# A change to a kernel

A Trainium2 kernel in raw Bass. Each change is traced through the code before it is run; then its result is given, and at the end why.

## The inputs

From the reference program:

~~~python
D_MODEL = 1024
BATCH = 1
SEQ = 2048
DEPTH = 1
DEC_BATCH = 8
DEC_SEQ = 4
PAST_LEN = 16384
PAGE_SIZE = 128
S5_WIDTH = D_MODEL // 2
S5_GROUP = 16
S5_GROUPS = S5_WIDTH // S5_GROUP
S5_STATE = 64
GLA_HEADS = 4
GLA_KEY_WIDTH = D_MODEL // 4
GLA_VAL_WIDTH = D_MODEL // 2
GLA_DK = GLA_KEY_WIDTH // GLA_HEADS
GLA_DV = GLA_VAL_WIDTH // GLA_HEADS
GLA_GATE_RANK = 16
GLA_TAU = 16.0
GLA_CHUNK = 64
D_FF = 4 * D_MODEL
EPS = 1e-6
OFF_U = 0
OFF_Q = OFF_U + S5_WIDTH
OFF_K = OFF_Q + GLA_KEY_WIDTH
OFF_V = OFF_K + GLA_KEY_WIDTH
OFF_R = OFF_V + GLA_VAL_WIDTH
OFF_A = OFF_R + GLA_VAL_WIDTH
OFF_GS = OFF_A + GLA_GATE_RANK
OFF_GG = OFF_GS + D_MODEL
IN_WIDTH = OFF_GG + D_MODEL
kernel_name = "s5_gla_gated_hybrid_step"
_drawn_inputs = setup_inputs
def setup_inputs(seed: int = 0) -> dict:
    key = jax.random.key(seed)
    ks = jax.random.split(key, 32)
    f32 = jnp.float32
    nrm = lambda i, shape, scale: jax.random.normal(ks[i], shape, f32) * scale
    n_idx = jnp.arange(S5_STATE, dtype=f32)[None, :]
    return {
        "x_prompt": nrm(0, (BATCH, SEQ, D_MODEL), 1.0),
        "x_sample": nrm(1, (DEC_BATCH, DEC_SEQ, D_MODEL), 1.0),
        "state_s5_re": nrm(2, (DEC_BATCH, S5_GROUPS, S5_STATE), 1.0),
        "state_s5_im": nrm(3, (DEC_BATCH, S5_GROUPS, S5_STATE), 1.0),
        "state_gla": nrm(4, (DEC_BATCH, GLA_HEADS, GLA_DK, GLA_DV), 0.5),
        "g_mix": 1.0 + nrm(5, (D_MODEL,), 0.02),
        "w_in": nrm(6, (D_MODEL, IN_WIDTH), D_MODEL ** -0.5),
        "lam_re": -0.5 + nrm(7, (S5_GROUPS, S5_STATE), 0.01),
        "lam_im": jnp.pi * n_idx + nrm(8, (S5_GROUPS, S5_STATE), 0.01),
        "log_dt": jax.random.uniform(ks[9], (S5_GROUPS,), f32, math.log(1e-3), math.log(1e-1)),
        "b_re": nrm(10, (S5_GROUPS, S5_STATE, S5_GROUP), (2.0 * S5_GROUP) ** -0.5),
        "b_im": nrm(11, (S5_GROUPS, S5_STATE, S5_GROUP), (2.0 * S5_GROUP) ** -0.5),
        "c_re": nrm(12, (S5_GROUPS, S5_GROUP, S5_STATE), (2.0 * S5_STATE) ** -0.5),
        "c_im": nrm(13, (S5_GROUPS, S5_GROUP, S5_STATE), (2.0 * S5_STATE) ** -0.5),
        "d_skip": nrm(14, (S5_GROUPS, S5_GROUP), 1.0),
        "w_s5_glu": nrm(15, (S5_WIDTH, S5_WIDTH), S5_WIDTH ** -0.5),
        "w_gate_up": nrm(16, (GLA_GATE_RANK, GLA_KEY_WIDTH), GLA_GATE_RANK ** -0.5),
        "b_gate": nrm(17, (GLA_KEY_WIDTH,), 0.01),
        "g_gla_norm": 1.0 + nrm(18, (GLA_DV,), 0.02),
        "w_s5_br": nrm(19, (S5_WIDTH, D_MODEL), S5_WIDTH ** -0.5),
        "w_gla_br": nrm(20, (GLA_VAL_WIDTH, D_MODEL), GLA_VAL_WIDTH ** -0.5),
        "w_out": nrm(21, (D_MODEL, D_MODEL), D_MODEL ** -0.5),
        "g_ffn": 1.0 + nrm(22, (D_MODEL,), 0.02),
        "w_ff1": nrm(23, (D_MODEL, D_FF), D_MODEL ** -0.5),
        "w_ff2": nrm(24, (D_FF, D_MODEL), D_FF ** -0.5),
        "g_final": 1.0 + nrm(25, (D_MODEL,), 0.02),
    }
def setup_inputs(seed=0):
    import zlib
    import numpy as np
    out = dict(_drawn_inputs(seed))
    spreads = {}
    factors = {'lam_re': 4.161, 'b_gate': 8.0, 'g_gla_norm': 8.0, 'g_ffn': 3.249, 'g_final': 2.777}
    for name, (base, spread) in spreads.items():
        noise = np.random.default_rng([zlib.crc32(name.encode()), seed]).standard_normal(out[name].shape)
        drawn = base * np.exp(spread * noise) if base else spread * noise
        out[name] = jnp.asarray(drawn.astype(out[name].dtype))
    for name, factor in factors.items():
        out[name] = (out[name] * factor).astype(out[name].dtype)
    return out
~~~

## The kernel

This version passes the check below. Parts that the changes do not touch are left out, as marked.

~~~python
from contextlib import ExitStack
import concourse.bass as bass
import numpy as np
from concourse import mybir
F32 = mybir.dt.float32
F32R = mybir.dt.float32r
U8 = mybir.dt.uint8
ALU = mybir.AluOpType
ACT = mybir.ActivationFunctionType
P = 128
D_MODEL = 1024
SEQ = 2048
# ... lines 13 to 20 left out
HALVES = 2
# ... lines 22 to 34 left out
WB = 4 * P
RING = 4
RAW = 2
J = 8
# ... lines 39 to 41 left out
UC = [NC, NC + 2 * QS]
# ... lines 43 to 65 left out
HALF_ITERS = IT_FF
FF_GROUPS = D_FF // (4 * P)
ITERS = HALF_ITERS + 4 * FF_GROUPS
MIXER_BLOCKS = HALF_ITERS * RING
PASSES = 3
HALF_TOKENS = [348, 348, 344]
SB = 348
QUADS = 2 * FF_GROUPS
STEPS7 = 7
ITEMS = ([("up", 0), ("up", 1), ("up", 2), ("down", 0, 0), ("down", 0, 1)]
         + [item for g in range(1, FF_GROUPS)
            for item in ([("up", q) for q in (2 * g + 1, 2 * g + 2) if q < QUADS] + [("down", g, 0), ("down", g, 1)])])
PASS_BLOCKS = len(ITEMS) * STEPS7
assert PASS_BLOCKS == 224
LEFT_COLS = NT[0] + NT[1] - 2 * HALF_TOKENS[0]
X_FROM = [None, 0, 2 * HALF_TOKENS[1]]
ORDER = [1, 5, 6, 2, 7, 3, 4]
# ... lines 83 to 94 left out
JOB_AT = {"k": (IT_A * RING + 12, 2, 2), "u": (IT_A * RING, 2, 2), "v": (IT_A * RING + 16, 2, 2),
          "gs": (IT_M1 * RING, 3, 2), "bs": (IT_M1 * RING + 2, 3, 1), "r": (IT_R * RING, 2, 2),
          "gg": (IT_M2 * RING, 3, 2), "bg": (IT_M2 * RING + 2, 3, 1), "glu": (IT_GLU * RING, 1, 1)}
def stored_blocks(job):
    at, step, n = JOB_AT[job[0]]
    return [at + step * job[1] + x for x in range(n)]
# ... lines 101 to 107 left out
assert len(LOADS) == MIXER_BLOCKS and sorted(LOADS) == list(range(IT_FF * RING))
HALF_BLOCKS = MIXER_BLOCKS
# ... lines 110 to 143 left out
SIDE = [A_O, A_M]
# ... lines 145 to 177 left out
NORM_BLOCKS = ([BLK[0], BLK[1], BLK[0], BLK[1]] + [[(0, n), (n, n)] for n in HALF_TOKENS])
# ... lines 179 to 203 left out
def hid_lo(q, v):
    return SLOT_LO[q % 3] + SB * BLOCK_AT[v]
def hid_hi(q, v):
    return SLOT_HI[q % 3] + SB * BLOCK_AT[v]
def item_at(p, item):
    return p * PASS_BLOCKS + ITEMS.index(item) * STEPS7
def up_count(p, q):
    return p * QUADS + q
def down_count(p, g, d):
    return (p * FF_GROUPS + g) * 2 + d
def dve_reads(p, item):
    n = p * (4 * QUADS + 28 * FF_GROUPS)
# ... lines 216 to 221 stand in the diff
SUM_STAGES = 6
SUM_BATCH = 4
SUM_DMAS = 8 * 2 * FF_GROUPS
Y_TILES = [0, 4, 1, 5, 2, 6, 3, 7]
# ... lines 226 to 231 left out
W_LANDED = [HALVES * MIXER_BLOCKS // RAW if s < RAW else 0 for s in range(RING)]
# ... lines 233 to 247 left out
def build(nc, xT, wpack, wa, wgu_d, vec_d, ident_d, masks_d, dmask_d, s5small, b_d, c_d, cbd_d, dcol_d,
# ... lines 249 to 256 left out
    s_up = nc.dram_tensor("up_sums", (QUADS, 4, P, WB), F32, kind="Internal").ap()
    s_down = nc.dram_tensor("down_sums", (FF_GROUPS, 4, 4, P, WB // 2), F32, kind="Internal").ap()
    with ExitStack() as ctx:
# ... lines 260 to 263 left out
        fa, ra = regions("f", F32), regions("r", F32R)
# ... lines 265 to 268 left out
        w_raw = sb("w_raw", [P, RAW, WB])
        w_hi = sb("w_hi", [P, RING, WB], F32R)
        w_lo = sb("w_lo", [P, RING, WB], F32R)
# ... lines 272 to 286 left out
        zero = sb("zero", [P, 1])
# ... lines 288 to 293 left out
        w_split = [sem(f"w_split{s}") for s in range(RING)]
# ... lines 295 to 339 left out
        w_high, x_made = sem("w_high"), sem("x_made")
# ... lines 341 to 344 left out
        relu_ready, sq_done, mixed_ready = sem("relu_ready"), sem("sq_done"), sem("mixed_ready")
        v_high, v_low = sem("v_high"), sem("v_low")
# ... lines 347 to 351 left out
        def rt(half, at, k=0):
            return tile(ra, half, at, k)
        def hf(half, at, k=0):
            return tile(ra, half, at, k).bitcast(F32)
        def fv(at, n):
            return fa[:, at:at + n]
# ... lines 358 to 412 left out
        def some(arena, at, count, n):
            return arena[:, at:at + count * SB].rearrange("p (z c) -> p z c", c=SB)[:, :, 0:n]
# ... lines 415 to 422 left out
        def plan_banks():
# ... lines 424 to 427 left out
            def take(key, sem_, count):
# ... lines 429 to 431 left out
                last[b] = sem_, count
# ... lines 433 to 462 left out
        def _(sp):
# ... lines 464 to 510 left out
            for half in range(HALVES):
                for i in range(IT_FF * RING):
# ... lines 513 to 516 left out
                    if g >= RAW:
                        sp.wait_ge(w_split[(g - RAW) % RING], (g - RAW) // RING + 1)
                    sp.dma_start(w_raw[:, g % RAW, :], wpack[LOADS[i]]).then_inc(w_landed[g % RAW], 16)
            def ffn_load(p, f):
                item, v = ITEMS[(f % PASS_BLOCKS) // STEPS7], ORDER[f % STEPS7]
                if f >= RING:
                    sp.wait_ge(w_split[f % RING], (HALVES * MIXER_BLOCKS + f) // RING)
                elif f < RAW:
                    g = HALVES * MIXER_BLOCKS - RAW + f
                    sp.wait_ge(w_split[g % RING], g // RING + 1)
                else:
                    sp.wait_ge(split_ready, SP_ALL + SP_MG + 1)
                if item[0] == "up":
# ... lines 530 to 536 left out
            def next_tokens(p, v):
                n = HALF_TOKENS[p + 1]
                sp.wait_ge(*ffn_used(item_at(p, ("up", QUADS - 1)) + ORDER.index(v)))
# ... lines 540 to 544 left out
            def next_root(p):
                n = 2 * HALF_TOKENS[p + 1]
                sp.wait_ge(pairs_read, dve_reads(p, ("up", QUADS - 1)) + 4)
                sp.wait_ge(root_stored, 32)
                sp.dma_start(fv(F_ROOT[p + 1], n), root_dram[:, X_FROM[p + 1]:X_FROM[p + 1] + n]).then_inc(root_back, 16)
            def output_store(p, i):
                m = Y_TILES[i]
                sp.wait_ge(y_ready, p * KT_D + i + 1)
                sp.dma_start(yT[1 - p, :, m * N:m * N + 2 * HALF_TOKENS[p]], x_both(p, m)).then_inc(tile_stored[m], 16)
            def residual_back(p, i):
                m, n = Y_TILES[i], 2 * HALF_TOKENS[p + 1]
                sp.wait_ge(tile_stored[m], 16 * (p + 2))
                sp.dma_start(x_both(p + 1, m), x1_dram[m, :, X_FROM[p + 1]:X_FROM[p + 1] + n]).then_inc(x_landed[m], 16)
            for p in range(PASSES):
                for f in range(p * PASS_BLOCKS, (p + 1) * PASS_BLOCKS):
                    if f == 1:
                        sp.wait_ge(sums_made, 16 * SUM_DMAS)
                    if p + 1 < PASSES:
                        last_up = item_at(p, ("up", QUADS - 1))
                        if f == last_up + 9:
# ... lines 565 to 568 left out
                        elif f == last_up + 12:
                            next_tokens(p, 2)
                        elif f == last_up + 13:
                            next_tokens(p, 7)
                        elif f == last_up + 14:
                            next_tokens(p, 3)
                        elif f == last_up + 17:
                            next_root(p)
                    if p:
                        i = f - (item_at(p, ("up", 1)) + SCALE_FROM + 10)
# ... lines 579 to 584 left out
            n = HALF_TOKENS[p]
            for b, t in enumerate((1, 0)):
                for i in range(KT_D // 2):
# ... lines 588 to 591 left out
                    first = 2 * HALF_TOKENS[0]
# ... lines 593 to 600 left out
        def _(pool):
            pool.memset(zero[:, :], 0.0)
            pool.drain()
            def split(g):
                s, rw = g % RING, w_raw[:, g % RAW, :]
# ... lines 606 to 613 stand in the diff
                down, g = unit % 2, unit // 2
                def blocks(v):
                    return (down_blocks(g, v) if down else up_blocks(g, v)).rearrange("j p n -> p j n")
                def sums(x):
                    return (s_down[g, x] if down else s_up[2 * g:2 * g + 2, x]).rearrange("j p n -> p j n")
# ... lines 619 to 646 left out
            for g in range(HALVES * MIXER_BLOCKS):
                if g == 1:
                    pool.wait_ge(ssum_ready, 1)
                split(g)
                while g >= 8 and done < SUM_DMAS and done < (g - 8) * SUM_DMAS // 176:
                    sum_step(done)
                    done += 1
# ... lines 654 to 660 stand in the diff
        def _(pe):
            def set_free(half, s, stage, n):
                pe.wait_ge(set_read[s], set_count(half, s, stage, n))
            def three(out, wh, wl, h, l, first, last, more=False):
# ... lines 665 to 672 left out
            def product(half, s, blocks, hi, lo):
                for n, (place, it) in enumerate(blocks):
                    pe.wait_ge(w_split[place], it + 1)
                    for q in range(4):
                        last = tiles_of(half, s, 4 * n + q, 4 * len(blocks), w_hi[:, place, q * P:(q + 1) * P],
                                        w_lo[:, place, q * P:(q + 1) * P], hi, lo)
                    last.then_inc(w_used[place], 1)
            def dense(half, job, b, x, hi, lo, part=None):
# ... lines 681 to 688 left out
                if b == 0:
                    pe.wait_ge(w_split[place], use)
                for q in range(4):
                    k = 4 * x + q
                    if part is not None:
                        pe.wait_ge(split_ready, half * SP_ALL + part + k + 1)
                    last = three(out, w_hi[:, place, q * P:(q + 1) * P], w_lo[:, place, q * P:(q + 1) * P],
# ... lines 696 to 717 left out
            def first_pair(half, stage, it, split, hi, lo, between=None):
# ... lines 719 to 721 left out
                for n in range(2):
                    if alone and n == 0:
                        for s in range(2):
                            if s:
                                set_free(half, s, stage, 0)
                            pe.wait_ge(w_split[2 * s], it + 1)
                            for k in range(4):
                                pe.wait_ge(split_ready, half * SP_ALL + split + k + 1)
                                last = tiles_of(half, s, k, KT_D, w_hi[:, 2 * s, k * P:(k + 1) * P],
# ... lines 731 to 735 left out
                    for s in range(2):
                        pe.wait_ge(w_split[2 * s + n], it + 1)
                    for q in range(4):
                        k = 4 * n + q
                        if half == 0 and split == SP_X and k == 0:
                            for b, (c0, cn) in enumerate(BLK[0]):
                                pe.wait_ge(split_ready if b else first_split, 1)
                                for s in range(2):
                                    three(ps[:, 3 * s + b, 0:cn], w_hi[:, 2 * s, 0:P], w_lo[:, 2 * s, 0:P],
# ... lines 745 to 747 left out
                        for s in range(2):
                            place = 2 * s + n
                            last = tiles_of(half, s, k, KT_D, w_hi[:, place, q * P:(q + 1) * P],
# ... lines 751 to 920 left out
            def output_columns(half, n):
# ... lines 922 to 927 left out
                else:
                    h, part = n // 2, n % 2
                    for x in range(4):
                        at = v_chunk(half, 4 * part + x) + h * DV
                        last = pe.transpose(ps[:, n % 2, x * C:(x + 1) * C], fv(at, DV), ident[:, :])
                last.then_inc(ocols_done, 1)
            def norm_parts(p, v, k):
                if p:
                    return NORM_BASE[p] + 2 * ORDER.index(v) + k // 2 + 1
# ... lines 937 to 941 left out
            def up_product(p, item, j):
                q, v, n, f = item[1], ORDER[j], HALF_TOKENS[p], item_at(p, item) + j
                use = up_count(p, q)
# ... lines 945 to 957 left out
                pe.wait_ge(w_split[s], (HALVES * MIXER_BLOCKS + f) // RING + 1)
                for k in range(4):
                    if q == 0:
                        pe.wait_ge(n_low, norm_parts(p, v, k))
                    last = three(out, w_hi[:, s, k * P:(k + 1) * P], w_lo[:, s, k * P:(k + 1) * P],
                                 ra[:, norm_hi(k, v):norm_hi(k, v) + n], ra[:, norm_lo(k, v):norm_lo(k, v) + n],
                                 k == 0 and v in (1, 5, 2), k == 3, more=v not in (1, 5, 2))
                last.then_inc(w_used[s], 1)
            def down_product(p, item, j):
                (g, d), v, n, f = item[1:], ORDER[j], HALF_TOKENS[p], item_at(p, item) + j
                s, reads = f % RING, dve_reads(p, item)
# ... lines 969 to 975 stand in the diff
                        bank_free((p, item, z, name))
                    elif v == 6:
                        pe.wait_ge(pairs_read, reads + 1 + z)
                    elif v == 7:
# ... lines 980 to 984 left out
                    for y in range(2):
                        w = (2 * z + y) * P
                        q = 2 * g + y
                        last = three(out, w_hi[:, s, w:w + P], w_lo[:, s, w:w + P],
                                     ra[:, hid_hi(q, v):hid_hi(q, v) + n], ra[:, hid_lo(q, v):hid_lo(q, v) + n],
# ... lines 990 to 1000 left out
            def end_sums():
                n = HALF_TOKENS[2]
# ... lines 1003 to 1009 left out
            def feed_forward():
                for p in range(PASSES):
                    for item in ITEMS:
                        for j in range(STEPS7):
                            if item[0] == "up":
# ... lines 1015 to 1036 left out
            def low_rank(half):
                set_free(half, 0, "gate", 0)
                pe.wait_ge(wa_split, half + 1)
                for k in range(KT_D):
                    at = SIDE[half] + S_WH + k * RANK_W
                    both, high = ra[:, at:at + RANK_W], ra[:, at:at + RANK]
# ... lines 1043 to 1160 left out
        def _(act):
# ... lines 1162 to 1226 left out
            def u_tile(half, m):
                at, uc = SIDE[half] + S_UP[m % 2], UC[half]
                up = fv(at, J * uc).rearrange("p (j c) -> p j c", j=J)
# ... lines 1230 to 1539 left out
            def weight_high(f):
                s = f % RING
                act.wait_ge(w_landed[s], 16 * (W_LANDED[s] + f // RING + 1))
                act.wait_ge(w_used[s], (HALVES * MIXER_BLOCKS + f) // RING)
                act.activation(w_hi[:, s, :], raw(s), ACT.Copy).then_inc(w_high, 1)
            def first_high(k, part):
                if part == 0:
                    act.wait_ge(n_mixed, 4 + 3 * k + 1)
                    act.activation(some(ra, norm_hi(k, 3), 3, SB), some(fa, norm_lo(k, 3), 3, SB), ACT.Copy).then_inc(n_high, 1)
                elif part == 1:
                    act.wait_ge(n_mixed, 4 + 3 * k + 2)
                    act.activation(some(ra, norm_hi(k, 2), 2, SB), some(fa, norm_lo(k, 2), 2, SB), ACT.Copy).then_inc(n_high, 1)
                else:
# ... lines 1553 to 1555 left out
                    act.activation(some(ra, norm_hi(k, 4), 1, SB), some(fa, norm_lo(k, 4), 1, SB), ACT.Copy).then_inc(n_high, 1)
            def second_out():
                for m in range(KT_D):
# ... lines 1559 to 1568 left out
                    if m < 4:
                        act.wait_ge(n_full, 2 * m + 2)
                        act.activation(ra[:, norm_hi(k, 1):norm_hi(k, 1) + SB], fv(norm_lo(k, 1), SB), ACT.Copy
# ... lines 1572 to 1575 left out
                        x1_square(1, m)
                    first_high(k, 0)
                    if m == KT_D - 1:
                        x1_square(1, m)
                        return
                    first_high(k, 1)
                    first_high(k, 2)
                    if m == KT_D - 2:
                        weight_high(0)
                        weight_high(1)
            def first_copy(p, item, j):
                use = up_count(p, item[1])
                x, name, reads = ((0, "a", 1), (2, "c", 2), (1, "a", 3))[j]
                if use:
                    before = p, item
                    if item[1]:
                        before = p, ITEMS[max(i for i in range(ITEMS.index(item)) if ITEMS[i][0] == "up")]
                    else:
                        before = p - 1, ("up", QUADS - 1)
                    act.wait_ge(pairs_read, dve_reads(*before) + reads)
                n = HALF_TOKENS[p]
                act.activation(fv(F_T[x], n), ps[:, BANK[p, item, 0, name], 0:n], ACT.Copy).then_inc(first_copied, 1)
            def square(p, q, v):
                n, x = HALF_TOKENS[p], (1, 3, 7, 2).index(v)
                if v == 2:
                    act.wait_ge(pairs_read, dve_reads(p, ("up", q)) + 4)
                else:
                    act.wait_ge(relu_ready, 3 * up_count(p, q) + x + 1)
                act.activation(fv(hid_lo(q, v), n), fv(hid_lo(q, v), n), ACT.Square).then_inc(sq_done, 1)
            def hidden_high(p, q, part):
                n, use = HALF_TOKENS[p], up_count(p, q)
                if part == 0:
                    act.wait_ge(sq_done, 4 * use + 2)
                else:
                    act.wait_ge(mixed_ready, 4 * use + part + 1)
                if part == 2:
                    act.wait_ge(sq_done, 4 * use + 4)
                v, count = ((1, 2), (5, 2), (2, 2), (4, 1))[part]
                act.activation(some(ra, hid_hi(q, v), count, n), some(fa, hid_lo(q, v), count, n), ACT.Copy
                               ).then_inc(v_high, 1)
            def token_scale(p, v, ks):
                n = HALF_TOKENS[p]
# ... lines 1618 to 1622 left out
            def token_high(p, v, b):
                n = HALF_TOKENS[p]
                if v in (1, 3, 2):
                    act.wait_ge(n_full, FULL_BASE[p] + {1: 4, 3: 12, 2: 16}[v])
                if v in (5, 6, 4, 7):
                    act.wait_ge(n_mixed, T_BASE[p] + 2 * (5, 6, 4, 7).index(v) + b + 1)
                act.activation(norm_pair(ra, True, v, b, n), norm_pair(fa, False, v, b, n), ACT.Copy).then_inc(n_high, 1)
            def prepare(p, i):
                if 1 <= i <= 8:
                    token_scale(p, (1, 7, 3, 2)[(i - 1) // 2], (0, 1) if i % 2 else (2, 3))
                elif i == 9:
                    token_high(p, 1, 0)
                    token_high(p, 1, 1)
                elif i in (10, 11):
                    token_high(p, 5, i - 10)
                elif i in (12, 13):
                    token_high(p, 6, i - 12)
                elif i in (14, 15):
                    token_high(p, 2, i - 14)
                elif i in (16, 17, 18):
                    for b in range(2):
                        token_high(p, (7, 3, 4)[i - 16], b)
            def y_square(p, i):
                if i < 4:
                    act.wait_ge(pairs_read, dve_reads(p, ("down", FF_GROUPS - 1, 1)))
                else:
                    act.wait_ge(pairs_read, dve_reads(p + 1, ITEMS[0]))
                if i >= 2:
                    act.wait_ge(sq_used, 6 * (p + HALVES) + i - 1)
                act.activation(fv(F_SQ if i else F_TOTAL, 2 * HALF_TOKENS[p]), x_both(p, Y_TILES[i]), ACT.Square
                               ).then_inc(sq_ready, 1)
            def end_square(t, low):
                p, n = PASSES - 1, HALF_TOKENS[PASSES - 1]
                tensor, start = fa.find(F_X)
                src = tensor[:, 0:KT_D * W].rearrange("p (m c) -> p m c", c=W)[:, (6 if low else 2):(8 if low else 4),
                                                                            t * n:(t + 1) * n]
                act.activation(some(fa, END_SQ[t] + (2 * SB if low else 0), 2, n), src, ACT.Square).then_inc(sq_ready, 1)
            def feed_forward():
                ending, last_up = ("down", FF_GROUPS - 1), ("up", QUADS - 1)
# ... lines 1662 to 1668 stand in the diff
                            if item[0] == "up":
                                if j < 3:
                                    first_copy(p, item, j)
                                if j == 1 and p == 0 and q == 0:
                                    first_high(3, 1)
# ... lines 1674 to 1687 left out
                                if item == last_up and j == 5:
                                    square(p, q, 7)
                                    hidden_high(p, q, 0)
                                elif item == last_up and j == 6:
                                    square(p, q, 2)
                                    hidden_high(p, q, 1)
                            if f + RING < PASSES * PASS_BLOCKS:
                                weight_high(f + RING)
                            if item[0] == "up" and j == 6:
                                if item == last_up:
                                    hidden_high(p, q, 2)
                                    hidden_high(p, q, 3)
                                else:
# ... lines 1701 to 1708 stand in the diff
                                i = 7 * item[2] + j
                                prepare(p + 1, i)
                                if i in (10, 11, 13):
                                    y_square(p, (10, 11, 13).index(i))
                            elif p and item == ITEMS[0]:
                                prepare(p, 14 + j)
                                if j >= 5:
                                    y_square(p - 1, j - 2)
                            elif p and item == ITEMS[1] and j < 3:
                                y_square(p - 1, 5 + j)
                            elif item == (*ending, 1):
# ... lines 1720 to 1729 left out
                n = HALF_TOKENS[PASSES - 1]
# ... lines 1731 to 1817 left out
        def _(dve):
            def tt(out, a, b, op):
                return dve.tensor_tensor(out, a, b, op)
# ... lines 1821 to 1827 left out
            def low_part(half, n, full, hi, lo):
                dve.wait_ge(hi_ready, half * SP_ALL + n + 1)
                tt(lo, full, hi, ALU.subtract).then_inc(split_ready, 1)
# ... lines 1831 to 1933 left out
            def s5_tables():
# ... lines 1935 to 1958 left out
                tt(q_im, q_im, tmp, ALU.subtract).then_inc(tables_ready, 1)
# ... lines 1960 to 1979 left out
                for half_t in range(2):
                    t0, n = 8 * half_t, 8
                    part = [P, n, J, S5_GROUP]
# ... lines 1983 to 2208 left out
            def times_r(half, n):
# ... lines 2210 to 2217 left out
                h, part = n // 2, n % 2
# ... lines 2219 to 2258 left out
            def branches(half):
# ... lines 2260 to 2279 left out
                def merge_low_block(m, b):
# ... lines 2281 to 2283 left out
                    last = tt(lo[:, c0:c0 + cn], y[:, c0:c0 + cn], hi[:, c0:c0 + cn], ALU.subtract)
# ... lines 2285 to 2311 left out
                before = None
                for m in range(KT_D):
                    dve.wait_ge(gs_ready, half * KT_D + m + 1)
                    for b in range(NB[half]):
                        s5_block(m, b)
                        dve.drain()
                        if before:
                            add_block(*before)
                        before = m, b
# ... lines 2321 to 2325 left out
                add_block(*before)
# ... lines 2327 to 2353 left out
            def negated(out, a, b):
                return dve.scalar_tensor_tensor(out, a, -1.0, b, ALU.mult, ALU.subtract)
            def second_out():
                for m in range(KT_D):
# ... lines 2358 to 2360 left out
                    lo = {v: fv(norm_lo(k, v), SB) for v in ORDER}
                    dve.wait_ge(n_full, 2 * m + 2)
                    if m < 4:
                        tt(lo[5], lo[1], lo[7], ALU.subtract).then_inc(n_mixed, 1)
                        dve.wait_ge(n_high, m + 1)
                        dve.wait_ge(n_mixed, m + 1)
                        tt(ra[:, norm_lo(k, 1):norm_lo(k, 1) + SB], lo[1],
                           ra[:, norm_hi(k, 1):norm_hi(k, 1) + SB].bitcast(F32), ALU.subtract
# ... lines 2369 to 2371 left out
                    tt(lo[7], lo[3], lo[7], ALU.subtract).then_inc(n_mixed, 1)
# ... lines 2373 to 2376 left out
                    for v, count, part in ((3, 3, 1), (2, 2, 2), (4, 1, 3)):
                        dve.wait_ge(n_high, 4 + 3 * k + part)
                        dve.wait_ge(n_mixed, 4 + 3 * k + (2 if part == 1 else 3))
                        tt(some(ra, norm_lo(k, v), count, SB), some(fa, norm_lo(k, v), count, SB),
                           some(ra, norm_hi(k, v), count, SB).bitcast(F32), ALU.subtract).then_inc(n_low, 1)
                        if part == (1 if m == KT_D - 1 else 3):
                            x1_add(1, m)
            def up_sum(p, item, out, t, name):
                n, q = HALF_TOKENS[p], item[1]
                tt(fv(hid_lo(q, out), n), fv(F_T[t], n), ps[:, BANK[p, item, 0, name], 0:n], ALU.add).then_inc(pairs_read, 1)
# ... lines 2387 to 2391 left out
            def relu(p, q, v, op, t):
                h = fv(hid_lo(q, v), HALF_TOKENS[p])
                dve.scalar_tensor_tensor(h, h, 0.0, root_of(p, t), op, ALU.mult).then_inc(relu_ready, 1)
            def last_relu(p, item):
                n = HALF_TOKENS[p]
                dve.scalar_tensor_tensor(fv(hid_lo(item[1], 2), n), ps[:, BANK[p, item, 0, "a"], 0:n], 0.0, root_of(p, 0),
                                         ALU.min, ALU.mult).then_inc(pairs_read, 1)
            def hidden_mix(p, q, v):
                n = HALF_TOKENS[p]
                lo = {x: fv(hid_lo(q, x), n) for x in ORDER}
                if v == 5:
                    dve.wait_ge(sq_done, 4 * up_count(p, q) + 3)
                    last = tt(lo[5], lo[1], lo[7], ALU.subtract)
                elif v == 7:
                    last = tt(lo[7], lo[3], lo[7], ALU.subtract)
                elif v == 6:
                    dve.drain()
                    last = negated(lo[6], lo[5], lo[3])
                else:
                    dve.wait_ge(sq_done, 4 * up_count(p, q) + 4)
# ... lines 2412 to 2424 stand in the diff
                    up_sum(p, item, 1, 0, "b")
                    if not first:
                        if q == 0:
                            root_wait(p)
                        dve.drain()
# ... lines 2430 to 2433 left out
                        dve.drain()
                        relu(p, q, 3, ALU.min, 1)
                elif j == 5:
                    up_sum(p, item, 7, 1, "c")
                    if not first:
# ... lines 2439 to 2448 stand in the diff
                        dve.drain()
                    last_relu(p, item)
                    if first:
                        relu(p, q, 1, ALU.max, 0)
# ... lines 2453 to 2465 stand in the diff
                t = 0 if v in (1, 2, 4) else 1
                low = v in (5, 7, 4)
                for z in range(2):
                    m = 2 * d + z + (4 if low else 0)
                    if z:
                        dve.wait_ge(*ffn_used(item_at(p, item) + j))
                    else:
                        dve.wait_ge(x_made, STEPS7 * down_count(p, g, d) + j + 1)
# ... lines 2474 to 2476 left out
                    tt(x, x, ps[:, BANK[p, item, z, name], 0:n], ALU.subtract if low else ALU.add).then_inc(pairs_read, 1)
            def token_mix(p, v, b):
                n = HALF_TOKENS[p]
                lo = {x: norm_pair(fa, False, x, b, n) for x in ORDER}
                if v == 5:
                    dve.wait_ge(n_full, FULL_BASE[p] + 8)
                    last = tt(lo[5], lo[1], lo[7], ALU.subtract)
# ... lines 2484 to 2489 left out
                else:
                    last = tt(lo[7], lo[3], lo[7], ALU.subtract)
                last.then_inc(n_mixed, 1)
            def token_low(p, v, b):
                n = HALF_TOKENS[p]
                dve.wait_ge(n_high, NORM_BASE[p] + 2 * ORDER.index(v) + b + 1)
                dve.wait_ge(n_mixed, T_BASE[p] + {1: 0, 5: 2, 6: 4, 2: 4, 7: 6, 3: 6, 4: 4}[v] + b + 1)
                tt(norm_pair(ra, False, v, b, n), norm_pair(fa, False, v, b, n), norm_pair(ra, True, v, b, n).bitcast(F32),
                   ALU.subtract).then_inc(n_low, 1)
            def prepare(p, i):
                if i in (5, 6):
                    token_mix(p, 5, i - 5)
                elif i in (7, 8):
                    if i == 7:
                        dve.drain()
                    token_mix(p, 6, i - 7)
                elif i in (9, 10):
                    token_low(p, 1, i - 9)
                elif i in (11, 12):
                    token_low(p, 5, i - 11)
                elif i == 13:
                    dve.drain()
                    token_mix(p, 4, 0)
                    token_mix(p, 4, 1)
                elif i == 14:
                    token_low(p, 6, 0)
                    token_low(p, 6, 1)
                elif i == 15:
                    token_low(p, 2, 0)
                    token_low(p, 2, 1)
                    token_mix(p, 7, 0)
                elif i == 16:
                    token_mix(p, 7, 1)
                    token_low(p, 7, 0)
                    token_low(p, 7, 1)
                elif i in (17, 18):
                    for b in range(2):
                        token_low(p, (3, 4)[i - 17], b)
            def y_add(p, i):
                total, square = fv(F_TOTAL, 2 * HALF_TOKENS[p]), fv(F_SQ, 2 * HALF_TOKENS[p])
# ... lines 2530 to 2532 left out
            def y_scale(p, i):
                m, n = Y_TILES[i], 2 * HALF_TOKENS[p]
# ... lines 2535 to 2538 left out
            def end_sum(b, t):
                n = HALF_TOKENS[PASSES - 1]
                dve.wait_ge(sq_ready, KT_D * N_Y[PASSES - 1] + 4 + 3 + b)
                dve.drain()
                u = some(fa, END_SQ[t], 2, n)
                tt(u, u, some(fa, END_SQ[t] + 2 * SB, 2, n), ALU.add).then_inc(ssum_ready, 1)
            def end_scale(b, t):
                p, n = PASSES - 1, HALF_TOKENS[PASSES - 1]
# ... lines 2547 to 2550 left out
                                                    ALU.mult, ALU.mult)
                    if m % 2:
                        last.then_inc(y_ready, 1)
            def feed_forward():
# ... lines 2555 to 2579 stand in the diff
                                if i >= 12:
                                    y_add(p, i - 11)
                            elif p and item == ITEMS[0] and j >= 5:
                                y_add(p - 1, j - 2)
                            elif p and item == ITEMS[1]:
# ... lines 2585 to 2588 left out
                            elif p and item == ITEMS[2]:
                                if j + STEPS7 - SCALE_FROM < KT_D:
                                    y_scale(p - 1, j + STEPS7 - SCALE_FROM)
                            elif item == (*ending, 1) and j in (1, 2, 3):
# ... lines 2593 to 2601 left out
            for half in range(HALVES):
                if half == 0:
# ... lines 2604 to 2613 left out
                    for b, (c0, cn) in enumerate(BLK[0]):
                        dve.wait_ge(hi_ready if b else first_hi, 1)
                        tt(x_lo[:, c0:c0 + cn], x[:, c0:c0 + cn], x_hi[:, c0:c0 + cn], ALU.subtract
# ... lines 2617 to 2637 left out
                parts = ra[:, wa_h:wa_h + KT_D * RANK_W].rearrange("p (k n) -> p k n", k=KT_D)
                dve.tensor_copy(parts[:, :, 0:RANK_LO], full[:, :, 0:RANK_LO])
                dve.drain()
                tt(parts[:, :, RANK_LO:RANK_W], full[:, :, 0:RANK], parts[:, :, 0:RANK].bitcast(F32), ALU.subtract
                   ).then_inc(wa_split, 1)
                for at in S_UP if half else ():
                    up = fv(SIDE[half] + at, J * UC[half]).rearrange("p (j c) -> p j c", j=J)
                    dve.memset(up[:, DEC_SEQ:J, NC:NC + QS], 0.0).then_inc(u_pad, 1)
                    dve.memset(up[:, 0:DEC_SEQ, NC + QS:UC[half]], 0.0).then_inc(u_pad, 1)
# ... lines 2647 to 2672 left out
def lay_out(a):
# ... lines 2674 to 2680 left out
    def tile_blocks(w):
        k, m = w.shape[0] // P, w.shape[1] // P
        w = w.reshape(k // 4, 4, P, m, P).transpose(3, 0, 2, 1, 4)
        return w.reshape(m, k // 4, P, WB)
# ... lines 2685 to 2688 left out
    stages = [tile_blocks(u_v).reshape(-1, P, WB), tile_blocks(a["w_s5_glu"]).reshape(-1, P, WB)]
    def merged(g, br):
        return np.concatenate([tile_blocks(g), tile_blocks(br)], axis=1).reshape(-1, P, WB)
    stages += [merged(gs, a["w_s5_br"]), tile_blocks(r).reshape(-1, P, WB), merged(gg, a["w_gla_br"]),
               tile_blocks(a["w_out"]).reshape(-1, P, WB)]
    up = tile_blocks(a["w_ff1"]).reshape(FF_GROUPS, 8, P, WB)
    down = tile_blocks(a["w_ff2"]).transpose(1, 0, 2, 3)
    stages += [up[0], up[1]]
    for g in range(FF_GROUPS):
        stages.append(down[g])
        if g + 2 < FF_GROUPS:
            stages.append(up[g + 2])
    wpack = np.ascontiguousarray(np.concatenate(stages))
    assert wpack.shape == (ITERS * RING, P, WB), wpack.shape
# ... lines 2703 to 2767 left out
~~~

## The check

Each version is built for the chip and then run in the instruction-level simulator with its race detector on. The run must end, and the outputs must be finite and agree with the reference within bounds. A version can fail by a data race, a semaphore race, a deadlock, NaN or inf, wrong values, a read of memory that it has not written, or a refusal by the build. The simulator fills memory that was never written with NaN and refuses most reads of bytes that still belong to an earlier tile. The race detector takes semaphore waits and drains, with what follows from them, as order. Queue order serves between TensorE's matmuls and transposes, except in the row-tile case below; on another engine it does not order a compute instruction's write after an earlier compute instruction's read, whatever the distance. It also counts as data races, when nothing orders them, two engines on one PSUM bank and 32-partition quadrant, reads included; two matmuls from different row tiles of one tiling mode into one bank and quadrant; and two Pool instructions in which different Q7 cores both read or both write the same 16 partitions, the cores being counted from each operand's start partition. A wait on an engine's compute instruction covers its earlier compute instructions. Most reads of SBUF or PSUM bytes last written under another tensor's name are refused, padding included.

## Change 1, to the kernel above

~~~diff
--- before.py
+++ after.py
@@ -216,6 +216,18 @@
     for other in ITEMS[:ITEMS.index(item)]:
         n += 4 if other[0] == "up" else 14
     return n
+PART_STEPS = [[(0, 1), (2, 3), (4, 5), (6,), (7,), (8,), (9,), (10,)],
+              [(), (0,), (1,), (2,), (3,), (4,), (5,), (6,), (7,), (8,), (9,), (10,)]]
+HIGH_STEPS = [(1, 2, 3), (3, 4, 5)]
+def quad_before(x, j):
+    for back in (0, 1):
+        if x - back >= 1 and ITEMS[x - back - 1][0] == "up" and ITEMS[x - back - 1] != ("up", QUADS - 1):
+            yield ITEMS[x - back - 1][1], ITEMS[x - back][0] == "down", STEPS7 * back + j
+def hidden_parts(x, j):
+    return [(q, part) for q, down, step in quad_before(x, j) if step < len(PART_STEPS[down])
+            for part in PART_STEPS[down][step]] + ([(QUADS - 1, 7 + j)] if ITEMS[x - 1] == ("up", QUADS - 1) and j < 4 else [])
+def hidden_highs(x, j):
+    return [(q, HIGH_STEPS[down].index(step) + 1) for q, down, step in quad_before(x, j) if step in HIGH_STEPS[down]]
 SUMS_AFTER = [("up", 0), ("up", 1)]
 SUMS_STEP = [3, 3]
 SUM_OF = {5: 0, 6: 1, 7: 2, 3: 3}
@@ -606,8 +618,8 @@
                 pool.wait_ge(w_landed[g % RAW], (g // RAW + 1) * 16)
                 if g >= RING:
                     pool.wait_ge(w_used[s], g // RING)
-                pool.tensor_tensor(w_hi[:, s, :], rw, zero[:, :].to_broadcast([P, WB]), ALU.subtract)
-                pool.drain()
+                pool.tensor_tensor(w_hi[:, s, :], rw, zero[:, :].to_broadcast([P, WB]), ALU.subtract).then_inc(w_high, 1)
+                pool.wait_ge(w_high, g + 1)
                 pool.tensor_tensor(w_lo[:, s, :], rw, w_hi[:, s, :].bitcast(F32), ALU.subtract
                                    ).then_inc(w_split[s], 1)
             def sum_dma(stage, unit, which):
@@ -654,7 +666,7 @@
             assert done == SUM_DMAS
             for f in range(PASSES * PASS_BLOCKS):
                 s = f % RING
-                pool.wait_ge(w_high, f + 1)
+                pool.wait_ge(w_high, HALVES * MIXER_BLOCKS + f + 1)
                 pool.tensor_tensor(w_lo[:, s, :], raw(s), w_hi[:, s, :].bitcast(F32), ALU.subtract
                                    ).then_inc(w_split[s], 1)
         @block.tensor
@@ -969,7 +981,7 @@
                 name = {1: "a", 6: "a", 7: "a", 4: "a", 5: "c", 3: "c", 2: "b"}[v]
                 pe.wait_ge(w_split[s], (HALVES * MIXER_BLOCKS + f) // RING + 1)
                 if d == 0:
-                    pe.wait_ge(v_low, 4 * up_count(p, 2 * g + 1) + {1: 1, 3: 1, 5: 2, 7: 2, 2: 3, 6: 3, 4: 4}[v])
+                    pe.wait_ge(v_low, STEPS7 * up_count(p, 2 * g + 1) + j + 1)
                 for z in range(2):
                     out = bank_of((p, item, z, name))[:, 0:n]
                     if v in (1, 5, 2):
@@ -1662,7 +1674,6 @@
                 for p in range(PASSES):
                     for x, item in enumerate(ITEMS):
                         q = item[1]
-                        before = ITEMS[x - 1] if x and ITEMS[x - 1][0] == "up" and ITEMS[x - 1] != last_up else None
                         for j in range(STEPS7):
                             f = item_at(p, item) + j
                             act.wait_ge(*ffn_used(f))
@@ -1701,8 +1712,8 @@
                                     square(p, q, 7)
                                     square(p, q, 2)
                                     hidden_high(p, q, 0)
-                            if before and j < 3:
-                                hidden_high(p, before[1], j + 1)
+                            for q, part in hidden_highs(x, j):
+                                hidden_high(p, q, part)
                             if p and item == SUMS_AFTER[1] and j == SUMS_STEP[1] + 1:
                                 norm_root(N_Y[p - 1], Y_ROOT)
                             if item[0:2] == ending and p + 1 < PASSES:
@@ -2412,13 +2423,17 @@
                     dve.drain()
                     last = negated(lo[4], lo[6], lo[2])
                 last.then_inc(mixed_ready, 1)
-            def hidden_low(p, q, part):
-                n = HALF_TOKENS[p]
-                dve.wait_ge(v_high, 4 * up_count(p, q) + part + 1)
-                dve.wait_ge(mixed_ready, 4 * up_count(p, q) + (3 if part < 2 else 4))
-                v, count = ((1, 2), (5, 2), (2, 2), (4, 1))[part]
-                tt(some(ra, hid_lo(q, v), count, n), some(fa, hid_lo(q, v), count, n),
-                   some(ra, hid_hi(q, v), count, n).bitcast(F32), ALU.subtract).then_inc(v_low, 1)
+            def hidden_low(p, q, x):
+                n, v = HALF_TOKENS[p], ORDER[x]
+                dve.wait_ge(v_high, 4 * up_count(p, q) + {1: 1, 3: 1, 5: 2, 7: 2, 2: 3, 6: 3, 4: 4}[v])
+                dve.wait_ge(mixed_ready, 4 * up_count(p, q) + {1: 1, 5: 3, 6: 4, 2: 4, 7: 3, 3: 3, 4: 4}[v])
+                tt(ra[:, hid_lo(q, v):hid_lo(q, v) + n], fv(hid_lo(q, v), n), ra[:, hid_hi(q, v):hid_hi(q, v) + n].bitcast(F32),
+                   ALU.subtract).then_inc(v_low, 1)
+            def hidden_part(p, q, x):
+                if x < 4:
+                    hidden_mix(p, q, (5, 7, 6, 4)[x])
+                else:
+                    hidden_low(p, q, x - 4)
             def up_step(p, item, j):
                 q, first, last_up = item[1], p == 0 and item[1] == 0, item[1] == QUADS - 1
                 if j == 3:
@@ -2439,10 +2454,8 @@
                         dve.drain()
                         relu(p, q, 7, ALU.max, 1)
                     if last_up:
-                        hidden_mix(p, q, 5)
-                        hidden_mix(p, q, 7)
-                        hidden_mix(p, q, 6)
-                        hidden_low(p, q, 0)
+                        for x in (0, 1, 2, 4):
+                            hidden_part(p, q, x)
                 elif j == 6:
                     if first:
                         root_wait(p)
@@ -2453,13 +2466,9 @@
                         relu(p, q, 3, ALU.min, 1)
                         relu(p, q, 7, ALU.max, 1)
                     if last_up:
-                        hidden_low(p, q, 1)
-                        hidden_mix(p, q, 4)
-                        hidden_low(p, q, 2)
-                    else:
-                        hidden_mix(p, q, 5)
-                        hidden_mix(p, q, 7)
-                        hidden_mix(p, q, 6)
+                        hidden_part(p, q, 5)
+                        hidden_part(p, q, 3)
+                        hidden_part(p, q, 6)
             def down_step(p, item, j):
                 (g, d), n, v = item[1:], HALF_TOKENS[p], ORDER[j]
                 name = {1: "a", 6: "a", 7: "a", 4: "a", 5: "c", 3: "c", 2: "b"}[v]
@@ -2555,25 +2564,20 @@
                 ending, last_up = ("down", FF_GROUPS - 1), ("up", QUADS - 1)
                 for p in range(PASSES):
                     for x, item in enumerate(ITEMS):
-                        before = ITEMS[x - 1] if x and ITEMS[x - 1][0] == "up" and ITEMS[x - 1] != last_up else None
                         for j in range(STEPS7):
                             f = item_at(p, item) + j
-                            if p and item == ITEMS[0]:
+                            if p and item == ITEMS[0] and j < 3:
                                 prepare(p, 14 + j)
                             if item[0] == "up":
                                 if j >= 3:
                                     dve.wait_ge(*ffn_used(f))
                                 up_step(p, item, j)
+                                if p and item == ITEMS[0] and j >= 3:
+                                    prepare(p, 14 + j)
                             else:
                                 down_step(p, item, j)
-                            if before and j < 3:
-                                q = before[1]
-                                if j == 0:
-                                    hidden_mix(p, q, 4)
-                                    hidden_low(p, q, 0)
-                                hidden_low(p, q, j + 1)
-                            if item == (*ending, 0) and j == 0:
-                                hidden_low(p, QUADS - 1, 3)
+                            for q, part in hidden_parts(x, j):
+                                hidden_part(p, q, part)
                             if item[0:2] == ending and p + 1 < PASSES:
                                 i = 7 * item[2] + j
                                 prepare(p + 1, i)
~~~

### Trace

1. The diff, in order.
 - Two tables and three helpers: `PART_STEPS`, `HIGH_STEPS`, `quad_before`, `hidden_parts`, `hidden_highs`.
 - Pool `split(g)`: the drain becomes `.then_inc(w_high, 1)` plus `pool.wait_ge(w_high, g + 1)`.
 - Pool feed-forward loop: the wait on `w_high` is raised by `HALVES * MIXER_BLOCKS`, called T here.
 - PE `down_product`: waits on `v_low` at seven per quad.
 - ACT: `before` is gone, and `for q, part in hidden_highs(x, j)` issues the high copies.
 - DVE: `hidden_low` does one product at a time, and `hidden_part` dispatches mixes and lows. `up_step` and the feed-forward loop use them, and part of `prepare(p, 14 + j)` moves after `up_step`.

2. Do the tables issue each part once? With FF_GROUPS 8 and QUADS 16, ITEMS is up0, up1, up2, down(0,0), down(0,1), up3, up4, down(1,0) and so on, with up15 at index 29.
 - For q=0 (followed by up1), steps 0 to 6 of up1 run parts 0-1, 2-3, 4-5, 6, 7, 8, 9, and up2 j=0 runs part 10.
 - For q=2 (followed by down(0,0)), parts start at step 1. The last, part 10, is step 11, which is down(0,1) j=4.
 - For q=15, `up_step` runs 0,1,2,4 and then 5,3,6. Items with `ITEMS[x - 1]` equal to up15 add 7 to 10.
 Each quad gets eleven parts, seven of them low. Complete.

3. Can PE wait for a low part that comes too late? down(0,0) waits for `7 * 1 + j + 1`, and q=1 has lows 1 to 6 finished in up2. Its seventh comes after `down_step` j=0, and PE needs it at j=6. In down(7,0), PE j=3 needs the fourth low of q=15, issued after `down_step` j=0. j=4, 5, 6 need parts issued after j=1, 2, 3. No cycle shows.

4. Are the new `hidden_low` waits enough? Lows overwrite `hid_lo` in place. v=1 waits for mix 5, which reads it. v=5 waits for count 3, after mix 6 reads it. v=6 and v=2 wait for 4, after mix 4. v=7 and v=3 wait for 3. The `v_high` map gives 1 for v 1 and 3, 2 for 5 and 7, 3 for 2 and 6, 4 for 4, matching the two-wide copies. Closed by these numbers. ACT copies part 1 at step 1, after DVE's mix 7 at step 0. On the down table ACT uses steps 3, 4, 5, after mixes at steps 2, 3, 4. Also closed.

5. Is `q` on ACT still the item's quad? `q = item[1]` stands outside `for j in range(STEPS7)`. In up1, j=1, `quad_before` yields (0, False, 1), so `hidden_highs` returns [(0, 1)] and the loop binds q to 0. Nothing printed restores it in this item. At j=6 the ordinary branch issues `square(p, q, 7)`, `square(p, q, 2)` and `hidden_high(p, q, 0)` with q=0 instead of 1. `square(0, 0, 7)` waits on `relu_ready` 3, long met, and squares `hid_lo(0, 7)` again in place. DVE writes those bytes under the `r` arena as low part 8 in up1 j=5, and the ACT instruction has no wait on that `v_low`. This is an SBUF conflict in the feed-forward. Quad 1 is also left with wrong squares. Lines 1674 to 1687 are left out, but the printed j=6 calls suffice.

6. Is the new Pool pair inside `split` ordered? For g=0: the first subtract raises `w_high` to 1, the wait takes 1, and the second reads `w_hi`. For a middle g=50 the count is 51 and only Pool has incremented. The other incrementer is ACT, `weight_high(f)`, so the last g needs a closer look.

7. Where can ACT's first increment fall? `second_out` issues `weight_high(0)` and `weight_high(1)` at m == KT_D - 2, before the last output tile is handled. `weight_high(0)` waits on `w_landed[0]` for load f=0 and on `w_used[0] >= T // RING`.
 - In `ffn_load`, f=0 gives g = T - 2, so SP waits for split T-2 only. Split T-1 is awaited by load f=1.
 - `w_used[0] >= T // RING` is the use of block T-4, place 0.
 - The out stage is the last 16 blocks, and with `tile_blocks` order m=6 owns T-4 and T-3, m=7 owns T-2 and T-1. `product` waits per block, so m=6 does not wait on `w_split[3]`. `n_full` 14, reached through `n_mixed`, concerns m=6.

8. Then for g = T-1: Pool has made T-1 increments when it issues the first subtract, and it waits for `w_high >= T`. ACT's `weight_high(0)` needs T-2 split, not T-1, so its increment can be the T-th. Pool's wait is then met while its own first subtract is in flight, and `w_lo` would read `w_hi` of slot 3 too early. The wait can be met by either engine's increment, with nothing printed ordering them. If the last pair used the interleaved form of `first_pair`, PE would wait on `w_split[3]` before finishing m=6. The name and the `product` routine speak against that for the last iteration, and the calls are left out.

9. Does the raised feed-forward wait have the same trouble? `w_high >= T + f + 1` needs all T Pool increments, since ACT's second increment comes behind load f=1, which awaits split T-1, and f+1 from ACT. Only f+1 ACT increments can supply the rest, so it is sound. The DVE operands are the same tensors with narrower widths, legal in SBUF.

10. Is the moved `prepare(p, 14 + j)` harmful? It keeps j order. For j >= 3 it runs after `up_step` and issues lows 3 and 4, or nothing, while PE's q=0 waits on `n_low` concern v=3 and v=4 at j=5 and j=6. DVE's `ffn_used(f)` waits at j=3 and 4 come earlier than those needs. It closes.

11. Weighing. Two faults stand. The rebound `q` on ACT is plain on the printed lines and corrupts the feed-forward from up1, as a data race or wrong values. The shared `w_high` at g = T-1 comes earlier in the run, at the end of the mixer, where two engines' increments can meet one wait. The forecast is a semaphore race first, with the data race on `hid_lo` as the near alternative. A pass is very unlikely.

Verdict before the run: it fails with a semaphore race (chance of passing: 4 in 100).

### Result

The version failed with a semaphore race.

~~~text
SemaphoreRace: Activation (I-24213) increments semaphore 238:w_high from 200 to 201 and is not ordered after Pool (I-3204)'s wait for it >= 200, which can be met by Pool (I-3202) (incremented it to 200) and also by this update: on hardware the wait may pass after either.
~~~

## Trying a fix

Step 8 found this race: Pool (I-3204) waits for `w_high` >= 200 at block 199, Pool (I-3202) supplies 200, and Activation (I-24213), likely `weight_high(0)`, could supply it instead. Activation must first wait for split 199, which follows Pool's wait. Step 5's rebound `q` is mended too, by renaming.

~~~diff
--- before.py
+++ after.py
@@ -1594,4 +1594,5 @@
                     first_high(k, 2)
                     if m == KT_D - 2:
+                        act.wait_ge(w_split[(HALVES * MIXER_BLOCKS - 1) % RING], HALVES * MIXER_BLOCKS // RING)
                         weight_high(0)
                         weight_high(1)
@@ -1713,6 +1714,6 @@
                                     square(p, q, 2)
                                     hidden_high(p, q, 0)
-                            for q, part in hidden_highs(x, j):
-                                hidden_high(p, q, part)
+                            for quad, part in hidden_highs(x, j):
+                                hidden_high(p, quad, part)
                             if p and item == SUMS_AFTER[1] and j == SUMS_STEP[1] + 1:
                                 norm_root(N_Y[p - 1], Y_ROOT)
~~~

The last split raises `w_split[3]` to 50 after Pool's wait for 200, so every Activation increment of `w_high` now follows it. The new wait could deadlock, but split 199 needs only `w_used[3]` at 49, block 195, which likely belongs to m=5, already passed. The renamed loop variable leaves `q` to the current item's squares. Left-out users of the changed counts remain the main risk. Chance of passing: 77 in 100.

The patched version passed the check.

The run confirms that the two edits together pass the check; the patched version was not run on a chip. The added wait cures the race, and gives up the overlap of `weight_high(0)` with split 199. A semaphore that Pool alone raises would keep it. The renaming was not tested alone. "Split 199 needs only `w_used[3]` at 49" is false: it also waits for `w_landed[1]` at 1600 and `w_high` at 200. Block 195's place in m=5 was a guess at left-out lines. "Activation must first wait for split 199" is too strict: an order after Pool's 200th increment would also do, such as a wait by Activation for `w_high` at 200 before `weight_high(0)`.

## Why change 1 failed

The deciding rule, which the message applies: an increment that a wait did not count, and that can stand in for one it counted, must be ordered after the wait, or after the increments that it counted. Before the change only ACT raised `w_high`, and `pool.drain()` ordered the Pool pair.

On a chip the wait could pass early too. Whether `w_lo` would then be wrong is unclear: both subtracts use the same partitions, and the Trainium skill's GPSIMD page has each core finish its own share first and warns only about partitions another core wrote. Not run.

The trace in hindsight. The forecast was right. Steps 7 and 8 decided it, with the same wait and rival increment as the message. Step 8 left open whether left-out PE calls tie block 199's split to ACT; it guessed not, from the name `first_pair` and from `product`, and the message settles that. Step 7's m = 6 ownership of blocks 196 and 197 also rested on left-out lines. Step 5 named a second fault, the ACT loop rebinding `q` before the j = 6 squares; the patched version does not have it, since it loops over `quad`. That fault's own outcome was not run.

To carry over. When a completion count on one engine is moved onto a semaphore that another engine also increments, look in each wait's case for an increment by the other engine that is ordered neither after the wait nor after the increments that it counts. Such an increment can stand in for one being waited for; here it was the first one at the handover.
